# A change to a kernel

A Trainium2 kernel in raw Bass. Each change is traced through the code before it is run; then its result is given, and at the end why.

## The inputs

From the reference program:

~~~python
D_MODEL = 1024
BATCH = 1
SEQ = 512
DEPTH = 2
DEC_BATCH = 8
DEC_SEQ = 8
PAST_LEN = 1024
PAGE_SIZE = 128
HEAD_DIM = 64
C_A = D_MODEL // 2
H_B = (D_MODEL // 2) // HEAD_DIM
C_B = H_B * HEAD_DIM
CONV_W = 31
H_C = D_MODEL // HEAD_DIM
KV_C = H_C // 4
H_IDX = 8
D_IDX = 64
TOPK_MAX = 256
Q_BLOCK = 128
N_GROUPS = 4
E_PER_GROUP = 4
N_EXPERTS = N_GROUPS * E_PER_GROUP
D_FF_E = D_MODEL // 2
TOP_K_INNER = 2
ROPE_THETA = 10000.0
RMS_EPS = 1e-6
LN_EPS = 1e-5
N_EVEN = (DEPTH + 1) // 2
N_ODD = DEPTH // 2
IN_EVEN = 2 * C_A + 3 * C_B + H_B
IN_ODD = H_C * HEAD_DIM + 2 * KV_C * HEAD_DIM + H_IDX * D_IDX + D_IDX + H_IDX
kernel_name = 'hybrid_conv_fox_dsa_hmoe_step'
~~~

The reference program's inputs, by name, type and shape:

~~~text
x_prompt: float32 [1, 512, 1024]
x_sample: float32 [8, 8, 1024]
state_conv: float32 [1, 8, 30, 512]
cache_fox_k: float32 [1, 80, 128, 8, 64]
cache_fox_v: float32 [1, 80, 128, 8, 64]
cache_fox_logf: float32 [1, 80, 128, 8]
cache_dsa_k: float32 [1, 80, 128, 4, 64]
cache_dsa_v: float32 [1, 80, 128, 4, 64]
cache_dsa_kidx: float32 [1, 80, 128, 64]
page_table: int32 [8, 8]
norm_mix_even: float32 [1, 1024]
w_in_even: float32 [1, 1024, 2568]
b_forget: float32 [1, 8]
w_dw: float32 [1, 31, 512]
b_dw: float32 [1, 512]
ln_conv_g: float32 [1, 512]
ln_conv_b: float32 [1, 512]
w_out_even: float32 [1, 1024, 1024]
norm_mix_odd: float32 [1, 1024]
w_in_odd: float32 [1, 1024, 2120]
w_out_odd: float32 [1, 1024, 1024]
norm_ffn: float32 [2, 1024]
w_group: float32 [2, 1024, 4]
b_group: float32 [2, 4]
w_router: float32 [2, 1024, 16]
b_router: float32 [2, 16]
w_gate: float32 [2, 16, 1024, 512]
w_up: float32 [2, 16, 1024, 512]
w_down: float32 [2, 16, 512, 1024]
norm_final: float32 [1024]
~~~

## The kernel

This version passes the check below. Parts that the changes do not touch are left out, as marked.

~~~python
from contextlib import ExitStack
import numpy as np
import concourse.bass as bass
from concourse import mybir
F32 = mybir.dt.float32
F16 = mybir.dt.float16
U32 = mybir.dt.uint32
I32 = mybir.dt.int32
ALU = mybir.AluOpType
ACT = mybir.ActivationFunctionType
X = mybir.AxisListType.X
D = 1024
SEQ = 512
NS = 8
DS = 8
NSAMP = NS * DS
TOK = SEQ + NSAMP
NT = 5
# ... lines 19 to 30 left out
DC = D // 128
# ... lines 32 to 72 left out
def rows(t):
    return 128 if t < 4 else NSAMP
REGIONS = {}
_at = 0
for _n, _w in (("H", NT * D), ("XT", DC * TOK), ("RING", RING * 4096), ("CR", 8192), ("A3", NT * 512),
               ("QT", 8 * TOK), ("X", 8640), ("WORK", 5120), ("IDENT", 128), ("SMALL", 168), ("ROPE", 320),
               ("CAUS", 512), ("ROUT", 320), ("ONES", 128), ("MISC", 480)):
    REGIONS[_n] = _at
    _at += _w
ARENA = _at
SHARED = (
    (GROUPS, "gate_mm up_mm down_mm silu hid ht_mm ht_ev y_ev"),
    (NE, "xgt xg_used"),
    (10, "out_mm out_add"),
# ... lines 87 to 92 stand in the diff
    (16, "xgx s_mm pt_a pt_v rsum pv rb_mm rb_ev o_ev"),
    (24, "ps_turned"),
    (32, "sb exp p_turned"),
    (64, "vnew"),
    (128, "xg weights"),
# ... lines 98 to 102 left out
    at = 0
# ... lines 104 to 109 left out
def trunk(nc, a, o):
    ctx = ExitStack()
    arena = ctx.enter_context(nc.sbuf_tensor("arena", [128, ARENA], F32))
    psum = ctx.enter_context(nc.psum_tensor("banks", [128, 4096], F32))
# ... lines 114 to 122 left out
    def S(name):
        name = split(name)[0]
        if name not in sems:
            sems[name] = ctx.enter_context(nc.semaphore(name))
        return sems[name]
    def upto(name, value):
        return value + split(name)[1]
    def past(value):
        return not isinstance(value, int) or value > 0
    def at(region, off, width, p0=0, p1=128):
        c = REGIONS[region] + off
        return arena[p0:p1, c:c + width]
    def bank(b, c0=0, c1=512, p0=0, p1=128):
        return psum[p0:p1, 512 * b + c0:512 * b + c1]
    def g3(ap, n):
        return ap.rearrange("p (n w) -> p n w", n=n)
    def bc_last(ap, n):
        return ap.unsqueeze(len(ap.shape)).broadcast_to(list(ap.shape) + [n])
    def bc_mid(ap, n):
        return ap.unsqueeze(1).broadcast_to([ap.shape[0], n] + list(ap.shape[1:]))
    h = g3(at("H", 0, NT * D), NT)
    xt = g3(at("XT", 0, DC * TOK), DC)
    ring = [at("RING", 4096 * i, 4096) for i in range(RING)]
    ident = at("IDENT", 0, 128)
# ... lines 147 to 153 left out
    wrout = [g3(at("ROUT", 160 * i, 160), DC) for i in range(2)]
    mean_m = at("ONES", 0, 128)
    k_new_odd = g3(at("ONES", 0, 128), 2)
    before16 = at("MISC", 0, 64).bitcast(F16)
    ones16 = at("MISC", 64, 64).bitcast(F16)
    slot16 = at("MISC", 128, 64).bitcast(F16)
    tokid16 = at("MISC", 192, 3).bitcast(F16)
    bvec = at("MISC", 196, 48)
    ssq = at("MISC", 244, 5)
    rstd = at("MISC", 250, 5)
    mx = at("MISC", 460, 4)
    nmx = at("MISC", 464, 2)
    esum = at("MISC", 256, 4)
    rsum = at("MISC", 260, 4)
    esum_s = at("MISC", 466, 2)
    rsum_s = at("MISC", 264, 2)
    idxc = [at("MISC", 266 + i, 1).bitcast(U32) for i in range(2)]
    lft = g3(at("MISC", 268, 40), NT)
    max8 = at("MISC", 308, 8)
    wis = g3(at("MISC", 316, 40), NT)
    wcol = at("MISC", 356, 4)
    new_mask = at("MISC", 364, 8, 64, 128)
    pages = at("MISC", 372, NS * NPG, 0, 1).bitcast(I32)
# ... lines 177 to 183 stand in the diff
    A1 = g3(at("CR", NT * 1024, NT * 512), NT)
    A2 = g3(at("WORK", 0, NT * 512), NT)
    A3 = g3(at("A3", 0, NT * 512), NT)
    tail_odd = g3(at("CR", 7680, NT * 72), NT)
    qt = g3(at("QT", 0, 8 * TOK), 8)
# ... lines 189 to 220 left out
    wtail = [g3(at("WORK", 3072, 8 * w), DC) for w in (32, TAIL[1])]
    tail_t = at("QT", 0, TOK)
# ... lines 223 to 240 left out
    def rt_buf(off, width):
        return at("WORK", 4096 + off, width)
# ... lines 243 to 246 left out
    xgt = [g3(at("X", 2048 + 1280 * i, 1280), DC) for i in range(2)]
    y2 = [at("X", 5632, 512), at("X", 6144, 512), at("QT", 4096, 512), at("XT", 4096, 512)]
    sil2, hid2, ht2 = [[at("X", c + 256 * i, 256) for i in range(2)] for c in (6656, 7168, 7680)]
    yout = at("X", 4608, 1024)
    sil = at("X", 5632, 512)
    hid = g3(at("X", 6144, 512), 4)
    ybuf = [at("CR", 1024 * i, 1024) for i in range(8)] + [at("X", 1024 * i, 1024) for i in range(2)]
    lfa = g3(at("WORK", 3648, 512), NPG)
# ... lines 255 to 260 stand in the diff
    logits = g3(rt_buf(66, 100), NT)
    wts = rt_buf(166, 2 * NT)
    oh_both = g3(rt_buf(256, 160), 2)
    oh = [g3(rt_buf(256 + 80 * i, 80), NT) for i in range(2)]
    rtmp = [rt_buf(416 + 80 * i, 80) for i in range(4)]
    sm = [rt_buf(736 + 20 * i, 20) for i in range(8)]
    rowf = rtmp[2][:, 20:20 + 2 * NT]
    pick4 = rt_buf(900, 20)
    num16 = rt_buf(920, 16)
# ... lines 270 to 276 left out
    ranked_b = at("QT", 0, 257, 0, 64)
# ... lines 278 to 280 left out
    k_idx = [at("QT", 1024 * i, 1024) for i in range(NS // 2)]
# ... lines 282 to 290 left out
    wi_d = nc.dram_tensor("wi_scratch", (NSAMP, HI), F32, kind="Internal").ap()
    TILES = [(t, 128 * t, 128 * t + rows(t)) for t in range(NT)]
# ... lines 293 to 311 left out
    def h_ready(eng, n, t):
        if n == 0:
            eng.wait_ge(S(f"x_in_{min(t, 2)}"), 16 if t < 2 else 48)
        elif n % 2:
            eng.wait_ge(S(f"out_add{n // 2}"), upto(f"out_add{n // 2}", 5 + t + 1))
# ... lines 317 to 339 left out
    def _(sp):
# ... lines 341 to 345 left out
        def tokens(t):
            src = a["x_prompt"][128 * t:128 * t + 128, :] if t < 4 else a["x_sample"]
            sp.dma_start(h[0:rows(t), t, :], src).then_inc(S(f"x_in_{min(t, 2)}"), 16)
        tokens(0)
        sp.dma_start(ident, a["ident"]).then_inc(S("c_ident"), 16)
# ... lines 351 to 356 left out
        sp.dma_start(wtail[0][:, :, 0:TAIL[0]], g3(a["wtail0"], DC)).then_inc(S("c_late"), 16)
# ... lines 358 to 360 left out
        sp.dma_start(at("MISC", 0, 195), a["misc"]).then_inc(S("c_misc"), 16)
        sp.dma_start(at("ROUT", 0, 320), a["wrouter"]).then_inc(S("c_misc"), 16)
# ... lines 363 to 413 left out
        def weights(l, s, i, src):
            sp.dma_start(slots[l][s % 2][i], src).then_inc(S(f"weights{l}_{3 * (s % 2) + i}"), 16)
# ... lines 416 to 431 left out
        def experts(l):
# ... lines 433 to 439 left out
            first_weights(l, 0, 1)
            if l == 0:
                index_keys(24, 50)
            sp.wait_ge(S(f"out_mm{l}"), upto(f"out_mm{l}", 10))
# ... lines 444 to 450 stand in the diff
            sp.wait_ge(S(f"ranked{l}"), upto(f"ranked{l}", 1))
            for s in range(2, NE):
                k = sp.value_load(block_i[0:1, s:s + 1], min_val=0, max_val=3 * NE - 3)
                for i, name in enumerate((f"gate_mm{l}", f"up_mm{l}", f"down_mm{l}")):
# ... lines 455 to 464 left out
        def spilled(l):
            b = first_block(l, "moe")
            def turn(i):
# ... lines 468 to 476 left out
            further_rounds(sp, turn)
# ... lines 478 to 525 left out
        for t, c0, c1 in TILES:
            sp.wait_ge(S("y_ready"), t + 1)
            dst = o["y_prompt"][0, c0:c1, :] if t < 4 else o["y_sample"].rearrange("s j d -> (s j) d")
            sp.dma_start(dst, yfin[t][0:rows(t), :]).then_inc(S("y_out"), 16)
        sp.wait_ge(S("y_out"), 16 * NT)
    @block.gpsimd
    def _(pool):
        pool.memset(wtail[0], 0.0).then_inc(S("pads"), 1)
        for i in (0, 2):
            pool.memset(tick[i], 0.0).then_inc(S("pads"), 1)
# ... lines 536 to 541 left out
        def both(names, buf, c0, c1, axes, sem):
            pool.dma_start(o[names + "_prompt"].rearrange(axes[0], p=128), buf[:, 0:4, c0:c1]).then_inc(S(sem), 16)
            pool.dma_start(o[names + "_sample"].rearrange(axes[1]), buf[0:NSAMP, 4, c0:c1]).then_inc(S(sem), 16)
# ... lines 545 to 580 left out
        def norm_rows(l):
            for t, c0, c1 in TILES:
                pool.wait_ge(S(f"hn{2 * l + 1}"), upto(f"hn{2 * l + 1}", t + 1))
                pool.dma_start(hn_d[c0:c1, :], hn[t % 2][0:rows(t), :]).then_inc(S(f"hn_out{l}_{t % 2}"), 16)
        def after_wait(cell):
            return pool.tensor_tensor(cell, cell, cell, ALU.mult)
        def tables(l):
# ... lines 588 to 602 left out
            pool.memset(logits[:, :, :], 0.0).then_inc(S(f"tables{l}"), 1)
# ... lines 604 to 620 left out
        def spilled(l):
            pool.wait_ge(S(f"turns{l}"), upto(f"turns{l}", 1))
            pool.wait_ge(S(f"xg_used{l}"), upto(f"xg_used{l}", NE))
            def turn(n):
                pool.wait_ge(S(f"general{l}_"), n * TURN + STEPS["token"])
                after_wait(tick[2]).then_inc(S(f"general{l}_"), 1)
# ... lines 627 to 629 left out
                after_wait(tick[2]).then_inc(S(f"general{l}_"), 1)
            further_rounds(pool, turn)
        def combine(l):
# ... lines 633 to 635 left out
            for t in range(NT):
                for k in range(2):
                    i = 2 * t + k
                    pool.indirect_dma_start(ybuf[i][0:rows(t), :], None, y_d,
                                            bass.IndirectOffsetOnAxis(row_u[0:rows(t), NT * k + t:NT * k + t + 1], 0))\
# ... lines 641 to 647 left out
        pool.dma_start(wi_d, tail_odd[0:NSAMP, 4, 64:72]).then_inc(S("wi_out"), 16)
# ... lines 649 to 652 left out
        pool.dma_start(o["dsa_kidx_sample"].rearrange("a s j d -> (a s j) d"),
                       tail_odd[0:NSAMP, 4, 0:64])\
# ... lines 655 to 666 left out
    def _(pe):
        mm = pe.matmul
        def turn_h(n, t):
            pe.wait_ge(S(f"hn{n}"), upto(f"hn{n}", t + 1))
            if t - 1 > 0:
                pe.wait_ge(S(f"xt{n}"), upto(f"xt{n}", t - 1))
            for c in range(DC):
                b = 4 + 2 * (t % 2) + c // 4
# ... lines 675 to 689 stand in the diff
                for i in range(2):
                    last = mm(bank(b, 0, 256, 64 * i, 64 * i + 64), x[:, c, SEQ:TOK], w[:, c, 256 * i:256 * i + 256],
                              start=(c == first), stop=(c == end))
            return last
        def project_even(after):
            pe.wait_ge(S("c_ident"), 16)
            turn_h(0, 0)
            for b in range(NBLK[0]):
                k = first_block(0, "in") + b
                w = g3(ring[k % RING], DC)
                for t, c0, c1 in TILES:
# ... lines 701 to 709 left out
                    for c in range(DC if t < 4 else 0):
                        last = mm(bank(job % 4), xt[:, c, c0:c1], w[:, c, :], start=(c == 0), stop=(c == DC - 1))
                    if t == 4:
                        last = halves(job % 4, xt, w)
                    last.then_inc(S("proj_mm0"), 1)
                    after(job)
        def project_odd(beside):
            turn_h(2, 0)
            for t, c0, c1 in TILES:
# ... lines 719 to 723 left out
                for c in range(DC):
                    last = mm(bank(2, TAIL[1] * t, TAIL[1] * (t + 1), 0, rows(t)), xt[:, c, c0:c1], wtail[1][:, c, :],
                              start=(c == 0), stop=(c == DC - 1))
            last.then_inc(S("tail_mm1"), 1)
            for job in range(20):
                b, (t, c0, c1) = 3 - job // 5, TILES[INDEX_TILES[job] if job < 5 else job % 5]
# ... lines 730 to 734 left out
                w = g3(ring[k % RING], DC)
                for c in range(DC):
                    if t < 4:
                        last = mm(bank(job % 2), xt[:, c, c0:c1], w[:, c, :], start=(c == 0), stop=(c == DC - 1))
                    for i in range(2 if t == 4 else 0):
                        last = mm(bank(job % 2, 0, 256, 64 * i, 64 * i + 64), xt[:, c, SEQ:TOK],
                                  w[:, c, 256 * i:256 * i + 256], start=(c == 0), stop=(c == DC - 1))
# ... lines 742 to 745 left out
        def turn(l, job, src):
            if job - 2 > 0:
                pe.wait_ge(S(f"turn_ev{l}"), upto(f"turn_ev{l}", job - 2))
            for i, piece in enumerate(src):
                r = piece.shape[0]
                last = pe.transpose(bank(5 + job % 3, 128 * i, 128 * i + r), piece, ident[0:r, 0:r])
            last.then_inc(S(f"turned{l}"), 1)
        def attend(l, q, k, v, qb, keys, new_k, bias, vals, chunks, strip):
            jobs, where, sample = ride(l)
            prs_l, pts_l = prs_m[l], pts_m[l]
            def scores(j):
# ... lines 757 to 760 left out
                for a in range(2):
                    last = mm(bank(a, 0, n), q(2 * p + a)[:, 128 * t:128 * t + 128], k(2 * p + a)[:, 0:n], start=True,
                              stop=(l == 1))
                if l == 0:
                    for a in range(2):
                        c = 64 * a + 2 * p + a
                        last = mm(bank(a, 0, n), ident[64 * a:64 * a + 64, c:c + 1].broadcast_to([64, 128]),
                                  ckp[64 * a:64 * a + 64, 0:n], start=False, stop=True)
                last.then_inc(S(f"s_mm{l}"), 1)
            def turn_probs(j, turned):
# ... lines 771 to 777 left out
                for a in range(2):
                    for kt in range(where(j)[1] + 1):
                        last = pe.transpose(bank(2 + a, 128 * kt, 128 * kt + 128),
                                            sbp[j % 2][a][:, 128 * kt:128 * kt + 128], ident)
# ... lines 782 to 822 left out
            def turn_s(s, turned):
# ... lines 824 to 834 left out
                pe.transpose(bank(7, 8, 136, 0, 8), prs_l[s % 2][:, 1024:LK], ident).then_inc(S(f"ps_turned{l}"), 1)
# ... lines 836 to 849 left out
            def turn_o(s):
                pe.wait_ge(S(f"osum{l}"), upto(f"osum{l}", s + 1))
                pe.transpose(bank(7, 264, 392), o2, ident).then_inc(S(f"o_turned{l}"), 1)
# ... lines 853 to 907 left out
        def layer_mean(x):
            mm(bank(7), mean_m, x[:, 0:SEQ], start=True, stop=True)
            mm(bank(6, 0, 64), mean_m, x[:, SEQ:TOK], start=True, stop=True).then_inc(S("ln_mm"), 1)
        def out_project(l):
            pe.wait_ge(S(f"os_ev{l}"), upto(f"os_ev{l}", NS))
            pe.wait_ge(S(f"o_ev{l}"), upto(f"o_ev{l}", ride(l)[0]))
            def part(job, chunks, first, end):
                b, (t, c0, c1) = job // 5, TILES[job % 5]
                w = g3(ring[ring_of(first_block(l, "out") + b)], DC)
                for c in chunks if t < 4 else ():
                    last = mm(bank(out_bank(l, job)), xt[:, c, c0:c1], w[:, c, :], start=(c == first), stop=(c == end))
                if t == 4:
                    last = halves(out_bank(l, job), xt, w, chunks, first, end)
# ... lines 921 to 924 left out
            if l == 0:
                for job in range(6):
                    if job in (0, 5):
                        landed(job // 5)
                    part(job, range(4, DC), 4, 3)
# ... lines 930 to 936 left out
            for b in range(2):
                if l == 1:
                    landed(b)
                for t in range(NT):
# ... lines 941 to 945 left out
                    if l == 0 and job < 6:
                        last = part(job, range(4), 4, 3)
                    else:
                        last = part(job, range(DC), 0, DC - 1)
                    last.then_inc(S(f"out_mm{l}"), 1)
# ... lines 951 to 962 stand in the diff
            for t in range(NT):
                for s in range(t + 1):
                    mm(bank(1, NE * t, NE * t + NE), before16 if s == t else ones16, mask16[:, s, :],
                       start=(s == 0), stop=(s == t))
            for s in range(NT):
                last = mm(bank(2, 0, NE), ones16, mask16[:, s, :], start=(s == 0), stop=(s == NT - 1))
            last.then_inc(S(f"pos_mm{l}"), 1)
            pe.wait_ge(S(f"placed{l}"), upto(f"placed{l}", 1))
            for n in range(2 * NT):
                last = mm(bank(5, 0, NE), slot_of[:, n, :], tok_of[:, n, :], start=(n == 0), stop=(n == 2 * NT - 1))
            last.then_inc(S(f"list_mm{l}"), 1)
            pe.wait_ge(S(f"extra{l}"), upto(f"extra{l}", 1))
            for n in range(2 * NT):
                last = mm(bank(2, 16, 16 + NE, 0, 32), slot_x[:, n, :], tok_of[:, n, :], start=(n == 0),
                          stop=(n == 2 * NT - 1))
            last.then_inc(S(f"extra_mm{l}"), 1)
        def turn_x(l, s):
# ... lines 980 to 983 left out
            for c in range(DC):
                last = pe.transpose(bank(4 + 2 * par + c // 4, 128 * (c % 4), 128 * (c % 4) + n),
                                    xg[par][0:n, 128 * c:128 * c + 128], ident[0:n, 0:n])
            if UNITS[s] == 5:
                pe.wait_ge(S(f"xgx{l}"), upto(f"xgx{l}", 16))
                for c in range(DC):
                    last = pe.transpose(bank(6, 32 * c, 32 * c + 32), xg_x[:, 128 * c:128 * c + 128],
                                        ident[0:32, 0:32])
            last.then_inc(S(f"xg_used{l}"), 1)
        def features(b, w, x):
            for f in range(4):
                for c in range(DC):
                    last = mm(bank(b, 128 * f, 128 * f + 128), w[:, c, 128 * f:128 * f + 128], x[:, c, :],
                              start=(c == 0), stop=(c == DC - 1))
            return last
        def part_features(b, w, x, n):
            for c in range(DC):
                for j in range(128 // n):
                    last = mm(bank(b, 0, 4 * n, n * j, n * j + n), x[:, c, :], w[:, c, 4 * n * j:4 * n * j + 4 * n],
                              start=(c == 0), stop=(c == DC - 1))
            return last
        def experts(l):
# ... lines 1006 to 1008 left out
            def turn_hid(g):
                pe.wait_ge(S(f"hid{l}"), upto(f"hid{l}", g + 1))
                for i in range(PARTS[g][2] // 32):
                    last = pe.transpose(bank(1 + g % 2, 256 + 128 * i, 384 + 128 * i),
                                        hid2[g % 2][:, 128 * i:128 * i + 128], ident)
                last.then_inc(S(f"ht_mm{l}"), 1)
            def down(g):
# ... lines 1016 to 1022 left out
                for c in range(4):
                    j, i = divmod(c, n // 32)
                    for q in range(128 // n):
                        last = mm(bank(3, 0, 8 * n, n * q, n * q + n), ht2[g % 2][:, 128 * i + n * j:128 * i + n * j + n],
# ... lines 1027 to 1030 left out
            for g, (s, off, n) in enumerate(PARTS):
# ... lines 1032 to 1037 left out
                part_features(0, g3(slots[l][s % 2][0], DC), x, n).then_inc(S(f"gate_mm{l}"), 1)
# ... lines 1039 to 1046 left out
                part_features(1 + g % 2, g3(slots[l][s % 2][1], DC), x, n).then_inc(S(f"up_mm{l}"), 1)
# ... lines 1048 to 1053 left out
        def spilled(l):
            pe.wait_ge(S(f"turns{l}"), upto(f"turns{l}", 1))
            pe.wait_ge(S(f"y_ev{l}"), upto(f"y_ev{l}", GROUPS))
            def turn(n):
# ... lines 1058 to 1088 left out
        def turn_tail():
# ... lines 1090 to 1092 left out
            pe.transpose(bank(5, 0, 128, 0, 64), tail_t[:, SEQ:TOK], ident).then_inc(S("tail_mm0"), 1)
# ... lines 1094 to 1098 left out
        def sums_sample():
# ... lines 1100 to 1104 left out
            pe.transpose(bank(7, 0, 8, 0, 64), nlf, ident[0:8, 0:8]).then_inc(S("cum_mm"), 1)
# ... lines 1106 to 1170 left out
        def beside(at):
# ... lines 1172 to 1177 left out
            if h in (3, 5, 7, 9, 11):
# ... lines 1179 to 1181 left out
                turn_odd(2 + x, [A1[0:rows(t), t, 128 * i:128 * i + 128] for i in range(4)])
            if at == 9:
# ... lines 1184 to 1186 left out
                for p in range(4):
                    last = mm(bank(7, 8 * p, 8 * p + 8), qis[:, 128 * p:128 * p + 128], ki_new[:, 8 * p:8 * p + 8],
# ... lines 1189 to 1197 left out
            if at == 13:
                pe.wait_ge(S("relu_new"), 1)
                for p in range(4):
                    last = mm(bank(7, 32, 40, 64, 128), ohw[:, 56 - 16 * p:120 - 16 * p], rw_new[:, 8 * p:8 * p + 8],
# ... lines 1202 to 1209 left out
            if h in (15, 17, 19, 21, 23):
                t = (h - 15) // 2
                pe.wait_ge(S("k_roped"), 2 * t + 2)
                turn_odd(7 + t, [kdup[t % 2][0:rows(t), 128 * g:128 * g + 128] for g in range(4)])
            if h and h >= 25 and h % 2:
# ... lines 1215 to 1219 left out
                turn_odd(12 + n, [A0[0:rows(t), t, 512 * b + 128 * i:512 * b + 128 * i + 128] for i in range(4)])
# ... lines 1221 to 1236 left out
    def _(act):
        af = act.activation
        def norm(n):
            def square(t):
# ... lines 1241 to 1243 left out
                af(junk[0:rows(t), :], h[0:rows(t), t, :], ACT.Square, accum_out=ssq[0:rows(t), t:t + 1])\
                    .then_inc(S(f"sq{n}"), 1)
            def root(t):
                act.wait_ge(S(f"ms{n}"), upto(f"ms{n}", t + 1))
                cell = rstd[0:rows(t), t:t + 1]
                af(cell, cell, ACT.Sqrt).then_inc(S(f"root{n}"), 1)
            def scaled(t):
# ... lines 1251 to 1253 left out
                af(hn[t % 2][0:rows(t), :], h[0:rows(t), t, :], ACT.Copy, scale=rstd[0:rows(t), t:t + 1])\
# ... lines 1255 to 1257 left out
            af(tick[0], tick[0], ACT.Sqrt)
# ... lines 1259 to 1264 left out
                        scaled(t - 1)
                else:
                    root(t)
            if n in (2, 4):
# ... lines 1269 to 1274 stand in the diff
                act.wait_ge(S("pads"), 9)
                act.wait_ge(S("c_even"), 48)
            act.wait_ge(S("turned0"), job + 1)
            src = g3(bank(5 + job % 3), 4)[:, :, 0:rows(t)]
            if kind == 0 and t < 4:
                dst = ucp[:, :, 30 + 128 * t:158 + 128 * t]
            elif kind == 0:
                dst = ucs[:, :, :].rearrange("p c (s w) -> p c s w", s=NS)[:, :, :, 30:38]
                src = src.rearrange("p c (s i) -> p c s i", s=NS)
            else:
                dst = qt[:, 4 * kind - 4:4 * kind, 128 * t:128 * t + rows(t)]
            af(dst, src, ACT.Copy).then_inc(S("turn_ev0"), 1)
        def project_even():
            for job in range(5 * NBLK[0]):
                b, t = job // 5, job % 5
                dst, f, sc = ((A0[:, t, 0:512], ACT.Copy, 1.0), (A0[:, t, 512:1024], ACT.Sigmoid, 1.0),
                              (A1[:, t, :], ACT.Copy, 0.125), (A2[:, t, :], ACT.Copy, 1.0),
                              (A3[:, t, :], ACT.Copy, 1.0))[b]
# ... lines 1293 to 1295 left out
                if t < 4:
                    last = af(dst, bank(job % 4), f, scale=sc)
                for i in range(2 if t == 4 else 0):
                    last = af(dst[0:NSAMP, 256 * i:256 * i + 256], bank(job % 4, 0, 256, 64 * i, 64 * i + 64), f, scale=sc)
                last.then_inc(S("proj_ev0"), 1)
                if job == 4:
                    act.wait_ge(S("tail_mm0"), 1)
                    af(tail_t[:, 0:SEQ], bank(4), ACT.Copy).then_inc(S("tail_ev0"), 1)
                    af(tail_t[:, SEQ:TOK], bank(5, 0, NSAMP), ACT.Copy).then_inc(S("tail_ev0"), 1)
                for t in U_TURNS.get(job, ()):
                    turned(t)
                if job == 10:
                    act.wait_ge(S("lf_dve"), 1)
                    af(lf_tmp[0], lf_tmp[0], ACT.Exp).then_inc(S("lf_act"), 1)
                    act.wait_ge(S("lf_dve"), 2)
                    af(lf_tmp[0], lf_tmp[0], ACT.Ln).then_inc(S("lf_act"), 1)
                if 12 <= job < 22:
                    turned(job - 7)
        def project_odd(beside):
            act.wait_ge(S("tail_mm1"), upto("tail_mm1", 1))
            w = TAIL[1]
            af(tail_odd[:, 0:4, :], g3(bank(2, 0, 4 * w), 4), ACT.Copy).then_inc(S("tail_ev1"), 1)
            af(tail_odd[0:NSAMP, 4, :], bank(2, 4 * w, 5 * w, 0, NSAMP), ACT.Copy).then_inc(S("tail_ev1"), 1)
            for job in range(20):
                b, t = 3 - job // 5, INDEX_TILES[job] if job < 5 else job % 5
                dst, sc = ((A0[:, t, 0:512], 0.125), (A0[:, t, 512:1024], 0.125), (A3[:, t, :], 1.0),
# ... lines 1322 to 1325 left out
                if t < 4:
                    last = af(dst, bank(job % 2), ACT.Copy, scale=sc)
                for i in range(2 if t == 4 else 0):
                    last = af(dst[0:NSAMP, 256 * i:256 * i + 256], bank(job % 2, 0, 256, 64 * i, 64 * i + 64), ACT.Copy,
# ... lines 1330 to 1332 left out
        def attend(l, chunk0, nch):
            jobs, where, sample = ride(l)
            prs_l, pts_l = prs_m[l], pts_m[l]
            def exps(j):
# ... lines 1337 to 1339 left out
                for a in range(2):
                    x, c = sbp[j % 2][a][:, 0:n], 2 * (j % 2) + a
                    act.wait_ge(S(f"sb{l}"), upto(f"sb{l}", 2 * j + a + 1))
                    af(x, x, ACT.Exp, bias=mx[:, c:c + 1], scale=-1.0, accum_out=esum[:, c:c + 1])\
                        .then_inc(S(f"exp{l}"), 1)
            def probs(j):
# ... lines 1346 to 1349 left out
                af(ptp[j % 2][0][:, 0:n], bank(2, 0, n), ACT.Copy).then_inc(S(f"pt_a{l}"), 1)
                if l == 1:
                    act.wait_ge(S("p_turned1"), upto("p_turned1", 2 * j + 2))
                    af(ptp[j % 2][1][:, 0:n], bank(3, 0, n), ACT.Copy).then_inc(S("pt_v1"), 1)
            def spread(j):
# ... lines 1355 to 1357 left out
                af(rbp[j % 2], bank(4, 256, 384), ACT.Copy).then_inc(S(f"rb_ev{l}"), 1)
            def exp_s(s):
# ... lines 1360 to 1363 left out
                af(prs_l[s % 2], psum[:, 2560:2560 + LK], ACT.Exp, bias=nmx[:, s % 2:s % 2 + 1],
                   accum_out=esum_s[:, s % 2:s % 2 + 1]).then_inc(S(f"exp_s{l}"), 1)
            def probs_s(s):
# ... lines 1367 to 1369 left out
                af(pts_l[:, 0:512], bank(2), ACT.Copy)
                af(pts_l[0:8, 1024:1152], bank(7, 8, 136, 0, 8), ACT.Copy).then_inc(S(f"pts_a{l}"), 1)
            def out_s(s):
                act.wait_ge(S(f"o_turned{l}"), upto(f"o_turned{l}", s + 1))
                for par in range(2):
                    if l == 0:
                        src = g3(bank(7, 264, 392, 64 * par, 64 * par + 64), 4)[:, :, 0:2 * DS]
                        src = src.rearrange("p c (a q) -> p c a q", a=2)
                        last = af(xt[64 * par:64 * par + 64, chunk0:chunk0 + nch, SEQ + 8 * s:SEQ + 8 * s + 8],
                                  src[:, :, par, :], ACT.Copy)
                    else:
                        for half in range(2):
                            src = g3(bank(7, 264, 392, 64 * half, 64 * half + 64), 2)[:, :, 32 * half:32 * half + 32]
                            src = src.rearrange("p c (m a q) -> p c m a q", a=2, q=DS)
                            dst = xt[64 * par:64 * par + 64, 0:8, SEQ + 8 * s:SEQ + 8 * s + 8]
                            dst = dst.rearrange("p (c h m) q -> p c h m q", c=2, h=2)
                            last = af(dst[:, :, half, :, :], src[:, :, :, par, :], ACT.Copy)
# ... lines 1387 to 1414 left out
        def route(l):
            act.wait_ge(S(f"route_dve{l}"), upto(f"route_dve{l}", 1))
            af(sm[0], sm[0], ACT.Exp).then_inc(S(f"route_act{l}"), 1)
            act.wait_ge(S(f"route_dve{l}"), upto(f"route_dve{l}", 2))
            af(sm[4][:, 0:NT], sm[4][:, 0:NT], ACT.Exp).then_inc(S(f"route_act{l}"), 1)
        def experts(l):
            def store(g):
# ... lines 1422 to 1426 left out
                af(y2[i][:, 0:8 * n], bank(3, 0, 8 * n), ACT.Copy).then_inc(S(f"y_ev{l}"), 1)
# ... lines 1428 to 1431 left out
            for g, (s, off, n) in enumerate(PARTS):
# ... lines 1433 to 1435 left out
                af(sil2[g % 2][:, 0:4 * n], bank(0, 0, 4 * n), ACT.Silu).then_inc(S(f"silu{l}"), 1)
# ... lines 1437 to 1439 left out
        def spilled(l):
# ... lines 1441 to 1443 left out
            def turn(n):
                act.wait_ge(S(f"general{l}_"), n * TURN + STEPS["gate_up"])
                af(sil, bank(0), ACT.Silu).then_inc(S(f"general{l}_"), 1)
                act.wait_ge(S(f"general{l}_"), n * TURN + STEPS["down"])
                af(yout, psum[:, 2048:3072], ACT.Copy).then_inc(S(f"general{l}_"), 1)
                act.wait_ge(S(f"general{l}_"), n * TURN + STEPS["copied"])
                act.dma_start(y_d[bass.ds(n * CAP + NROWS, CAP), :], yout).then_inc(S(f"general{l}_"), 16)
            further_rounds(act, turn)
        norm(0)
        project_even()
        attend(0, 4, 4)
        af(tick[0], tick[0], ACT.Sqrt)
        act.wait_ge(S("ln_var"), 1)
        af(lnv, lnv, ACT.Sqrt).then_inc(S("ln_root"), 1)
        act.wait_ge(S("ln_done"), 1)
# ... lines 1459 to 1464 stand in the diff
        norm(2)
        def beside(at):
            h = at // 2 if at % 2 else None
            def turned(n, dst):
                act.wait_ge(S("turned1"), upto("turned1", n + 1))
                r = dst.shape[-1]
                src = bank(3 - n % 2, 0, r) if len(dst.shape) == 2 else g3(bank(3 - n % 2), 4)[:, :, 0:r]
                af(dst, src, ACT.Copy).then_inc(S("turn_ev1"), 1)
            def cols(t):
                return slice(128 * t, 128 * t + rows(t))
# ... lines 1475 to 1480 left out
            if 16 <= at < 28:
                for e in (2 * (at - 16), 2 * (at - 16) + 1):
# ... lines 1483 to 1486 left out
                    af(relu[e % 4][:, 0:n], bank(4 + 2 * (m % 2) + e % 2, 0, n), ACT.Relu).then_inc(S("relu"), 1)
# ... lines 1488 to 1492 left out
                t, b = n % 5, 1 - n // 5
                turned(12 + n, qt[:, 4 * b:4 * b + 4, cols(t)])
        project_odd(beside)
        beside(83)
# ... lines 1497 to 1502 stand in the diff
        norm(4)
    @block.vector
    def _(dve):
        v = dve
# ... lines 1507 to 1510 left out
        def tt(out, x, y, op):
            return v.tensor_tensor(out, x, y, op)
# ... lines 1513 to 1515 left out
        def mean_square(n, t):
            dve.wait_ge(S(f"sq{n}"), upto(f"sq{n}", t + 1))
            v.tensor_scalar(rstd[0:rows(t), t:t + 1], ssq[0:rows(t), t:t + 1], 1.0 / D, 1e-6, ALU.mult, ALU.add)\
                .then_inc(S(f"ms{n}"), 1)
        def inverse_root(n, t):
            dve.wait_ge(S(f"root{n}"), upto(f"root{n}", t + 1))
            step(v.reciprocal(rstd[0:rows(t), t:t + 1], rstd[0:rows(t), t:t + 1]))
        def normed(n, t):
# ... lines 1524 to 1528 left out
            v.tensor_scalar(hn[t % 2][0:rows(t), :], h[0:rows(t), t, :], rstd[0:rows(t), t:t + 1], None, ALU.mult)\
                .then_inc(S(f"hn{n}"), 1)
        def to_xt(n, t):
            dve.wait_ge(S(f"hn_t{n}"), upto(f"hn_t{n}", t + 1))
            for k in range(2):
                src = g3(bank(4 + 2 * (t % 2) + k), 4)[:, :, 0:rows(t)]
                last = tt(xt[:, 4 * k:4 * k + 4, 128 * t:128 * t + rows(t)], src,
                          bc_last(gain[n][:, 4 * k:4 * k + 4], rows(t)), ALU.mult)
            last.then_inc(S(f"xt{n}"), 1)
        def attend(l, chunk0, bias, beside=None):
# ... lines 1539 to 1563 left out
            def out(j):
# ... lines 1565 to 1567 left out
                tt(xt[:, chunk0 + p, 128 * t:128 * t + 128], bank(4, 0, 128), rbp[j % 2], ALU.mult)\
# ... lines 1569 to 1626 left out
                v.tensor_scalar(work, work, NEG, None, ALU.mult).then_inc(S("dve_chain"), 1)
# ... lines 1628 to 1661 left out
        def out_project(l):
            for job in range(10):
                b, t = job // 5, job % 5
                dve.wait_ge(S(f"out_mm{l}"), upto(f"out_mm{l}", job + 1))
                if t < 4:
                    dst = h[:, t, 512 * b:512 * b + 512]
                    last = tt(dst, dst, bank(out_bank(l, job)), ALU.add)
                for i in range(2 if t == 4 else 0):
                    dst = h[0:NSAMP, 4, 512 * b + 256 * i:512 * b + 256 * i + 256]
                    last = tt(dst, dst, bank(out_bank(l, job), 0, 256, 64 * i, 64 * i + 64), ALU.add)
                last.then_inc(S(f"out_add{l}"), 1)
# ... lines 1673 to 1682 left out
            v.tensor_reduce(top, vals, X, ALU.max).then_inc(S("dve_chain"), 1)
# ... lines 1684 to 1688 left out
            v.tensor_reduce(sm[7][:, 0:NT], tmp, X, ALU.max).then_inc(S("dve_chain"), 1)
            dve.wait_ge(S("dve_chain"), chained())
            tt(hot, tmp, bc_last(sm[7][:, 0:NT], 4), ALU.is_equal).then_inc(S("dve_chain"), 1)
            dve.wait_ge(S("dve_chain"), chained())
        def route(l):
# ... lines 1694 to 1701 stand in the diff
            first_max(glog, ghot, g3(sm[3], NT), gtop)
            v.memset(ghot[64:128, 4, :], 0.0).then_inc(S("dve_chain"), 1)
            dve.wait_ge(S("dve_chain"), chained())
            tt(g3(sm[0], NT), glog, bc_last(gtop, 4), ALU.subtract).then_inc(S(f"route_dve{l}"), 1)
            r4 = rtmp[0].rearrange("p (t g j) -> p t g j", t=NT, g=NG)
# ... lines 1707 to 1726 left out
            v.tensor_reduce(sm[2][:, 0:NT], g3(sm[0], NT), X, ALU.add).then_inc(S("dve_chain"), 1)
# ... lines 1728 to 1731 left out
            v.tensor_scalar(sm[3][:, 0:NT], sm[4][:, 0:NT], 1.0, None, ALU.add).then_inc(S("dve_chain"), 1)
# ... lines 1733 to 1744 left out
            some = rt_buf(416, 2 * NT * NE)
            step(tt(g3(some, 2), oh_both, bc_mid(at("A3", 2456, NT * NE), 2), ALU.mult))
            step(v.tensor_reduce(pos_of, some.rearrange("p (n e) -> p n e", e=NE), X, ALU.add))
            tt(slot_of, bc_mid(slot16, 2 * NT), bc_last(pos_of, 128), ALU.is_equal).then_inc(S(f"placed{l}"), 1)
            step(v.tensor_scalar(pos_x, pos_of, -float(CAP), None, ALU.add))
            tt(slot_x, bc_mid(slot16[:, 0:32], 2 * NT), bc_last(pos_x, 32), ALU.is_equal).then_inc(S(f"extra{l}"), 1)
            step(v.scalar_tensor_tensor(out=key, in0=cnt, scalar=16.0, in1=kofs, op0=ALU.mult, op1=ALU.add))
            step(tt(g3(square, NE), bc_mid(key, NE), bc_last(key, NE), ALU.is_gt))
# ... lines 1753 to 1756 left out
            step(tt(chosen, bc_mid(rank, NE), bc_last(rho, NE), ALU.is_equal))
            step(tt(g3(square, NE), chosen, bc_mid(blocks, NE), ALU.mult))
            step(v.tensor_reduce(block_f, g3(square, NE), X, ALU.add))
            v.tensor_copy(block_i, block_f[0:1, :]).then_inc(S(f"ranked{l}"), 1)
        def list_order(l):
            some = square[:, 0:(NE - 2) ** 2].rearrange("p (s e) -> p s e", e=NE - 2)
            step(tt(some, chosen[:, 2:NE, 2:NE], bc_mid(tok_f[:, 2:NE], NE - 2), ALU.mult))
# ... lines 1764 to 1769 left out
        def row_bases(l):
            by_expert = chosen.rearrange("p s e -> p e s")
            for dst, src in ((cap_e, caps), (base_e, bases)):
                step(tt(g3(square, NE), by_expert, bc_mid(src, NE), ALU.mult))
                step(v.tensor_reduce(dst, g3(square, NE), X, ALU.add))
        def row_keys(l):
            for k in range(2):
                rk = g3(rtmp[k], NT)
                step(tt(rk, pos, bc_mid(num16, NT), ALU.add))
# ... lines 1779 to 1819 left out
        def experts(l):
            def inputs(s):
                dve.wait_ge(S(f"xg_used{l}"), upto(f"xg_used{l}", s + 1))
                xgt_evac(l, s % 2, 4 + 2 * (s % 2), min(32 * UNITS[s], 128), None if UNITS[s] == 5 else f"xgt{l}")
                if UNITS[s] == 5:
                    tt(xgt[s % 2][:, :, 128:160], g3(bank(6, 0, 256), DC), bc_last(gain[2 * l + 1], 32), ALU.mult)\
# ... lines 1826 to 1834 left out
            for g, (s, off, n) in enumerate(PARTS):
# ... lines 1836 to 1852 left out
        def spilled(l):
            def turn(n):
# ... lines 1855 to 1867 left out
            further_rounds(dve, turn)
        def combine_tile(l, t):
            hv = h[0:rows(t), t, :]
            if t > 0:
                dve.wait_ge(S(f"yb{l}_{t}"), upto(f"yb{l}_{t}", 32))
            for k in range(2):
# ... lines 1874 to 1878 left out
                ins = v.scalar_tensor_tensor(out=hv, in0=ybuf[i][0:rows(t), :],
                                             scalar=wts[0:rows(t), NT * k + t:NT * k + t + 1], in1=hv,
# ... lines 1881 to 1884 left out
        def combine(l):
            n = 2 * l + 2
            for t in range(NT + 2):
# ... lines 1888 to 1893 left out
                if 1 <= t <= NT and l == 0:
                    dve.wait_ge(S("root2"), upto("root2", t))
                    cell = rstd[0:rows(t - 1), t - 1:t]
# ... lines 1897 to 1899 left out
        def final(t):
# ... lines 1901 to 1903 left out
            v.scalar_tensor_tensor(out=yfin[t][0:rows(t), :], in0=h[0:rows(t), t, :],
                                   scalar=rstd[0:rows(t), t:t + 1], in1=fin_g[0:rows(t), :], op0=ALU.mult,
                                   op1=ALU.mult).then_inc(S("y_ready"), 1)
        dve.wait_ge(S("c_small"), 16)
        for t in range(NT):
            mean_square(0, t)
            normed(0, t)
# ... lines 1911 to 1916 stand in the diff
        dve.wait_ge(S("tail_mm0"), 2)
        v.tensor_reduce(x3[1][:, 0:4, :], bank(4).rearrange("p (t j r) -> p t r j", t=4, j=4)[:, :, 0:TAIL[0], :], X,
                        ALU.add)
        step(v.tensor_reduce(x3[1][0:NSAMP, 4, :],
                             bank(5, 0, 128, 0, 64).rearrange("p (j r) -> p r j", j=4)[:, 0:TAIL[0], :], X, ALU.add))
        step(tt(x3[1], x3[1], bc_mid(bvec[:, 0:8], NT), ALU.add))
# ... lines 1923 to 1930 left out
        for t in range(NT):
            dve.wait_ge(S("proj_ev0"), 5 + t + 1)
            tt(A0[0:rows(t), t, 0:512], A0[0:rows(t), t, 0:512], A0[0:rows(t), t, 512:1024], ALU.mult)\
# ... lines 1934 to 1980 left out
        def over_chunks(dst, prompt, sample, sem, tmp):
            tt(g3(tmp[:, 0:1024], 2), prompt[:, 0:2, :], prompt[:, 2:4, :], ALU.add)
            step(tt(g3(tmp[:, 1024:1152], 2), sample[:, 0:2, :], sample[:, 2:4, :], ALU.add))
            tt(dst[:, 0:SEQ], tmp[:, 0:512], tmp[:, 512:1024], ALU.add)
            tt(dst[:, SEQ:TOK], tmp[:, 1024:1088], tmp[:, 1088:1152], ALU.add).then_inc(S(sem), 1)
        def layer_norm():
# ... lines 1987 to 1990 left out
            tt(conv_p, conv_p, bc_mid(bank(7), 4), ALU.subtract)
            step(tt(conv_s, conv_s, bc_mid(bank(6, 0, 64), 4), ALU.subtract))
# ... lines 1993 to 2000 left out
            tt(xt[:, 0:4, 0:SEQ], conv_p, bc_mid(lnv[:, 0:SEQ], 4), ALU.mult)
            tt(xt[:, 0:4, SEQ:TOK], conv_s, bc_mid(lnv[:, SEQ:TOK], 4), ALU.mult).then_inc(S("ln_done"), 1)
# ... lines 2003 to 2021 left out
        def rotate_heads(x, heads, t, sem, value):
            r = rows(t)
            rotate(x.rearrange("p (h d) -> p h d", h=heads), bc_mid(rope[0:r, t, 0:32], heads),
                   bc_mid(rope[0:r, t, 32:64], heads), sem, value)
# ... lines 2026 to 2077 left out
        v.tensor_copy(g3(idup[0:NSAMP, 4, :], 2), bc_mid(tail_odd[0:NSAMP, 4, 0:64], 2)).then_inc(S("i_roped"), 1)
# ... lines 2079 to 2087 left out
        v.tensor_scalar(wcol, wcol, float(HI) ** -0.5, None, ALU.mult).then_inc(S("dve_chain"), 1)
# ... lines 2089 to 2221 left out
def layout(inp):
# ... lines 2223 to 2239 left out
    bv = np.concatenate([a["b_forget"][0], a["b_group"][0], a["b_router"][0], a["b_group"][1], a["b_router"][1]])
# ... lines 2241 to 2275 left out
~~~

## The check

Each version is built for the chip and then run in the instruction-level simulator with its race detector on. The run must end, and the outputs must be finite and agree with the reference within bounds. A version can fail by a data race, a semaphore race, a deadlock, NaN or inf, wrong values, a read of memory that it has not written, or a refusal by the build. The simulator fills memory that was never written with NaN and refuses most reads of bytes that still belong to an earlier tile.

## Change 1, to the kernel above

~~~diff
--- before.py
+++ after.py
@@ -87,6 +87,7 @@
     (NT, "hn hn_t xt sq ms root combined"),
     (1, "route_mm mask pos_mm placed extra list_mm ranked tables extra_mm turns row_u qbd"),
     (2, "tail_mm tail_ev route_dve route_act tok"),
+    (3, "route_t route_ev"),
     (5 * NBLK[0], "proj_mm proj_ev"),
     (15, "turned turn_ev"),
     (8, "keys_used scored nmx_s exp_s pts_a pts_v pv_s osum o_turned os_ev"),
@@ -177,7 +178,8 @@
     spill_base = at("A3", 2376, 16)
     spill_used = at("A3", 2392, 16, 0, 1).bitcast(I32)
     spill_block = at("A3", 2408, 16, 0, 1).bitcast(I32)
-    tick = [at("MISC", 440 + i, 1, 0, 1) for i in range(3)]
+    tick = [at("MISC", 468 + i, 1, 0, 1) for i in range(3)]
+    fold = at("MISC", 436, 20)
     A0 = g3(at("CR", 0, NT * 1024), NT)
     conv_p = A0[:, 0:4, 512:1024]
     conv_s = g3(A0[:, 0, 0:256], 4)
@@ -255,6 +257,7 @@
     nlf = at("WORK", 4160, 64, 0, 8)
     fin_g = at("ROPE", 0, 1024)
     yfin = [at("X", 2048 + 1024 * i, 1024) for i in range(NT)]
+    part_logits = [at("QT", 4096 + 128 * t, 128) for t in range(4)] + [rt_buf(956, NSAMP)]
     tok_u = rt_buf(936, NE + 1).bitcast(U32)
     row_u = rt_buf(16, 2 * NT).bitcast(U32)
     mask16 = g3(rt_buf(26, 40).bitcast(F16), NT)
@@ -444,7 +447,7 @@
             first_weights(l, 0, 2)
             if l == 0:
                 index_keys(50, 58)
-            sp.wait_ge(S(f"route_mm{l}"), upto(f"route_mm{l}", 1))
+            sp.wait_ge(S(f"route_t{l}"), upto(f"route_t{l}", 3))
             first_weights(l, 1, 2)
             if l == 0:
                 index_keys(58, NS * NPG)
@@ -675,15 +678,28 @@
                 last = pe.transpose(bank(b, 128 * (c % 4), 128 * (c % 4) + rows(t)),
                                     hn[t % 2][0:rows(t), 128 * c:128 * c + 128], ident[0:rows(t), 0:rows(t)])
             last.then_inc(S(f"hn_t{n}"), 1)
-        def route_tile(l, t):
+        def route_strips(l, t):
             if t == 0:
                 pe.wait_ge(S("c_misc"), 16 * 6)
                 pe.wait_ge(S(f"out_add{l}"), upto(f"out_add{l}", 7))
+            if t == 4:
+                pe.wait_ge(S(f"out_add{l}"), upto(f"out_add{l}", 9))
             pe.wait_ge(S(f"xt{2 * l + 1}"), upto(f"xt{2 * l + 1}", t + 1))
+            b, c0 = (2, 128 * t) if t < 4 else (0, 0)
             for c in range(DC):
-                last = mm(bank(2, 20 * t, 20 * t + 20, 0, rows(t)), xt[:, c, 128 * t:128 * t + rows(t)],
-                          wrout[l][:, c, :], start=(c == 0), stop=(c == DC - 1))
-            if t == NT - 1:
+                j, n = c % 4, 32 if c < 4 else 20
+                last = mm(bank(b, c0, c0 + rows(t), 32 * j, 32 * j + n), at("ROUT", 160 * l + 20 * c, n),
+                          xt[:, c, 128 * t:128 * t + rows(t)], start=(c < 4), stop=(c >= 4))
+            if t >= 2:
+                last.then_inc(S(f"route_t{l}"), 1)
+        def route_folds(l, tiles, turn):
+            pe.wait_ge(S(f"route_ev{l}"), upto(f"route_ev{l}", turn))
+            if turn == 1:
+                pe.wait_ge(S("fold"), 1)
+                pe.wait_ge(S(f"out_add{l}"), upto(f"out_add{l}", 9))
+            for t in tiles:
+                last = mm(bank(0, 128 + 20 * t, 148 + 20 * t, 0, rows(t)), part_logits[t], fold, start=True, stop=True)
+            if turn == 3:
                 last.then_inc(S(f"route_mm{l}"), 1)
         def halves(b, x, w, chunks=range(DC), first=0, end=DC - 1):
             for c in chunks:
@@ -951,12 +967,15 @@
                     if b == 1 and t >= 2:
                         turn_h(2 * l + 1, t - 2)
                     if b == 1 and t >= 3:
-                        route_tile(l, t - 3)
+                        route_strips(l, t - 3)
             turn_h(2 * l + 1, 3)
-            route_tile(l, 2)
+            route_strips(l, 2)
             turn_h(2 * l + 1, 4)
-            route_tile(l, 3)
-            route_tile(l, 4)
+            route_strips(l, 3)
+            route_folds(l, (0, 1, 2), 1)
+            route_strips(l, 4)
+            route_folds(l, (3,), 2)
+            route_folds(l, (4,), 3)
         def route(l):
             pe.wait_ge(S(f"out_add{l}"), upto(f"out_add{l}", 10))
             pe.wait_ge(S(f"mask{l}"), upto(f"mask{l}", 1))
@@ -1269,6 +1288,13 @@
                 root(NT - 1)
             if n == 2:
                 scaled(NT - 1)
+        def route_parts(l):
+            af(tick[2], tick[2], ACT.Exp)
+            for i, (t0, n) in enumerate(((0, 384), (3, 128), (4, NSAMP))):
+                act.wait_ge(S(f"route_t{l}"), upto(f"route_t{l}", i + 1))
+                src = bank(2, 128 * t0, 128 * t0 + n) if i < 2 else bank(0, 0, n)
+                dst = at("QT", 4096 + 128 * t0, n) if i < 2 else part_logits[4]
+                af(dst, src, ACT.Copy).then_inc(S(f"route_ev{l}"), 1)
         def turned(job):
             kind, t = job // 5, job % 5
             if job == 0:
@@ -1459,6 +1485,7 @@
         for c in range(4):
             af(xt[:, c, :], xt[:, c, :], ACT.Silu, bias=lnb[:, c:c + 1], scale=lng[:, c:c + 1]).then_inc(S("a_out"), 1)
         norm(1)
+        route_parts(0)
         route(0)
         experts(0)
         spilled(0)
@@ -1497,6 +1524,7 @@
         beside(87)
         attend(1, 0, 8)
         norm(3)
+        route_parts(1)
         route(1)
         experts(1)
         spilled(1)
@@ -1694,8 +1722,8 @@
             dve.wait_ge(S(f"tables{l}"), upto(f"tables{l}", 1))
             dve.wait_ge(S(f"route_mm{l}"), upto(f"route_mm{l}", 1))
             bv = bvec[:, 8 + 20 * l:28 + 20 * l]
-            tt(logits[:, 0:4, :], g3(bank(2, 0, 80), 4), bc_mid(bv, 4), ALU.add)
-            tt(logits[0:64, 4, :], bank(2, 80, 100, 0, 64), bv[0:64], ALU.add).then_inc(S("dve_chain"), 1)
+            tt(logits[:, 0:4, :], g3(bank(0, 128, 208), 4), bc_mid(bv, 4), ALU.add)
+            tt(logits[0:64, 4, :], bank(0, 208, 228, 0, 64), bv[0:64], ALU.add).then_inc(S("dve_chain"), 1)
             dve.wait_ge(S("dve_chain"), chained())
             glog, elog = logits[:, :, 0:4], logits[:, :, 4:20].rearrange("p t (g j) -> p t g j", g=NG)
             ghot, gtop = g3(sm[1], NT), sm[2][:, 0:NT]
@@ -1911,6 +1939,8 @@
             if t:
                 to_xt(0, t - 1)
         to_xt(0, NT - 1)
+        dve.wait_ge(S("c_ident"), 16)
+        v.tensor_reduce(fold, g3(ident, 4).rearrange("p j r -> p r j")[:, 0:20, :], X, ALU.add).then_inc(S("fold"), 1)
         x3 = [g3(lf_tmp[i], NT) for i in range(3)]
         dve.wait_ge(S("pads"), 9)
         dve.wait_ge(S("c_misc"), 16 * 6)
~~~

### Trace

1. The hunks, in order.
- SHARED gains `route_t` and `route_ev`, 3 counts a layer.
- `tick` moves from MISC 440..442 to 468..470; new `fold` is MISC 436..455.
- `part_logits`: QT 4096..4607 for t=0..3, WORK 5052..5115 for t=4.
- SP waits `route_t`>=3 in place of `route_mm`>=1 before `first_weights(l, 1, 2)`.
- `route_strips` writes bank 2 (t<4) or bank 0 (t=4) by partition strips; `route_folds` writes bank 0, columns 128..227.
- The PE call order in `out_project` changes.
- ACT `route_parts`: an Exp on `tick[2]` and three PSUM copies, called after `norm(1)` and `norm(3)`.
- DVE `route` reads bank 0 instead of bank 2.
- DVE writes `fold` from `ident` and increments `fold`.

2. Layout. MISC holds 480 columns. `mx` is 460..463, `nmx` 464..465, `esum_s` 466..467, so `tick` at 468..470 meets no printed name. `fold` begins where `pages` ends if NPG=1024/128=8 (372+64=436). QT is 8*576=4608 wide and 4096+512=4608 fits exactly. WORK: 4096+956+64=5116<=5120; `tok_u` ends at 936+17=953. No region grows.

3. Strip arithmetic. Old `wrout[l][:, c, :]` is ROUT column 160l+20c, width 20. Now it is lhsT [128, n] with rhs `xt` [128, rows], output n partitions from 32j. For c=0..3: n=32, start, partitions 0-31, 32-63, 64-95, 96-127. For c=4..7: n=20, accumulating onto partitions 32j..32j+19. Rows r<20 of strip j hold chunk j plus chunk j+4. Rows 20..31 hold the next chunk's weights times the wrong `xt` chunk, finite values. Widest read: l=1, c=3, columns 220..251; c=7 reads 300..319, inside the 320 columns loaded under `c_misc`. Start partitions 0/32/64/96 are legal column tiles.

4. Do the start flags destroy a partial sum? The Trainium skill, PSUM — Partial Sum Buffer, says a first matmul clears the written-bits of its bank on its own quadrants only, and leaves data alone. Within one t, the four starts hit four quadrants, and c=4..7 follow before tile t+1 starts. Tile 1's starts clear tile 0's bits after tile 0 is finished; its data stay in columns 0..127. In bank 0, folds (0,1,2) write columns 128..187, `route_strips(l, 4)` writes 0..63, fold 3 188..207, fold 4 208..227. Each fold is a single start/stop matmul, so no open group loses bits.

5. The fold. `g3(ident, 4)` is [p, j, r] with column 32j+r; the sum over j for r<20 gives fold[p, r]=1 when p mod 32 = r. The matmul gives out[token, r] = sum over j of strip j row r, all eight chunks. Rows 20..31 are multiplied by 0 and are finite, since all 128 partitions were written by the n=32 matmuls. DVE reads `bank(0, 128, 208)` as 4×20 and `bank(0, 208, 228, 0, 64)`, matching 128+20t. `fold` is written after `wait_ge(S("c_ident"), 16)` and read after `pe.wait_ge(S("fold"), 1)`, which stays satisfied for l=1.

6. Counts. `route_t` increments at t=2,3,4: 3, the SHARED constant. `route_ev` increments three times. ACT i=0 waits 1 and reads bank 2 columns 0..383; i=1 waits 2, columns 384..511; i=2 waits 3, bank 0 columns 0..63. PE waits `route_ev` 1, 2, 3. Each semaphore has one incrementing engine. PE order: strips 0,1,2, `turn_h` 4, strips 3, folds turn 1, strips 4, folds turn 2, turn 3. ACT reaches `route_parts` after `norm`, which needs `out_add` and DVE only; `out_mm` job 10 precedes strips 2. No cycle shows in the printed lines.

7. Is bank 2 read by ACT while PE writes it? ACT's first copy, `af(dst, src, ACT.Copy)` with `src = bank(2, 0, 384)`, all 128 partitions, is released by `route_t`=1, the last matmul of strips 2. PE then runs `turn_h(2l+1, 4)` and `route_strips(l, 3)`, whose only wait is `pe.wait_ge(S(f"xt{2l+1}"), ... 4)`; `turn_h` waits on `hn`>=5 and `xt`>=3. `route_strips(l, 3)` writes `bank(2, 384, 512)` on all four quadrants. The first wait on `route_ev` stands in `route_folds(l, (0, 1, 2), 1)`, after strips 3. An indirect order would need `xt`=4 or `hn`=5 to follow ACT's copy; those come from DVE's `to_xt` and `normed`, which follow ACT's `root`, earlier than `route_parts`. No printed DVE line waits on `route_ev`. In the other direction, the copy waits for `route_t`>=1 only, and strips 3 raise it to 2. The columns are disjoint, but the same skill page states that two engines in one bank and quadrant collide whether or not the columns differ. The ACT read of bank 2 and the PE write of strips 3 are unordered.

8. Bank 0. Strips 4 wait `out_add`>=9 (job 8 added); folds turn 1 wait the same. `out_bank` is left out, so which job uses bank 0 cannot be settled. ACT i=2 reads `bank(0, 0, 64)` after `route_t`=3. PE next runs `route_folds(l, (3,), 2)`, waiting only `route_ev`>=2, and writes `bank(0, 188, 208)` on all quadrants. `route_ev`=2 comes from copy i=1, which precedes copy i=2, so fold 3 and copy i=2 are released together. This is a second unordered pair in one bank. Fold 4 waits `route_ev`>=3 and is ordered. DVE reads after `route_mm`, the last fold, and matmuls complete in order.

9. Bank 2, copy i=1: released by `route_t`=2; the next PE write of bank 2 is in `route`, after the wait `route_ev`>=3. Closed by that wait.

10. `tick[2]`. Pool clears only `for i in (0, 2)`, which covers `tick[2]`, under `pads`; ACT has waited `pads`>=9 in `turned`. Each pool turn squares it twice and ACT takes Exp once a layer: 1 for l=0, e for l=1, later squared a number of times set by left-out rounds. Pool's use in `spilled` follows `xg_used`, which follows PE's wait on `route_ev`, raised by later ACT instructions.

11. QT 4096.. held `qt` chunk 7; its readers precede `out_mm`, hence `route_t`. `y2[2]` reuses it later on ACT. The SP wait on `route_t`>=3 follows the last PE read of `xt` in strips 4, the same point `route_mm` marked before; the body of `first_weights` is left out.

12. Weighing. Values, shapes and counts are consistent, and no build refusal or deadlock follows from the printed lines. Steps 7 and 8 each give a PE write and an ACT read in one PSUM bank and quadrant with no semaphore between them, present on every schedule as a missing order. The first met is in layer 0: strips 3 into bank 2 against the copy of columns 0..383. The forecast is a data race by PSUM bank conflict.

Verdict before the run: it fails with a data race (chance of passing: 22 in 100).

### Result

The version failed with a data race.

~~~text
PsumBankConflict: PSUM bank conflict (core 0): PE WRITE(banks) and the earlier Activation READ(banks) both use PSUM bank 2, partitions 0-31, and nothing orders them: the earlier instruction is Activation instruction #183 and engine PE is only synchronized with Activation instructions through #181.
Prior Instruction I-15021 : ACT Activation wait:S[route_t]>=1 out=[dt.float32@arena_set+36864:[[53192, 128], [1, 384]]] in=[dt.float32@banks_set+1024:[[4096, 128], [1, 384]], 0, 1, 0] func=ActivationFunctionType.Copy  update:S[route_ev]++1
Current Instruction I-8317 :  PE Matmult wait:S[xt]>=9 out=[dt.float32@banks_set+1408:[[4096, 32], [1, 128]]] in=[dt.float32@arena_set+5504:[[53192, 128], [1, 128]], dt.float32@arena_set+52264:[[53192, 128], [1, 32]]] start_tensor_calc=True stop_tensor_calc=False tile_size=(128, 32) tile_position=(0, 0) 
~~~

## Trying a fix

Step 7 found it: PE's I-8317, after `xt`>=9, starts strips 3 in bank 2 while Activation #183 copies 384 columns. Step 8's bank 0 pair is the same slip. Strips 3 need `route_ev`>=1 beforehand, fold 3 needs `route_ev`>=3; bank moves would risk left-out users.

~~~diff
--- before.py
+++ after.py
@@ -683,4 +683,6 @@
                 pe.wait_ge(S("c_misc"), 16 * 6)
                 pe.wait_ge(S(f"out_add{l}"), upto(f"out_add{l}", 7))
+            if t == 3:
+                pe.wait_ge(S(f"route_ev{l}"), upto(f"route_ev{l}", 1))
             if t == 4:
                 pe.wait_ge(S(f"out_add{l}"), upto(f"out_add{l}", 9))
@@ -975,6 +977,5 @@
             route_folds(l, (0, 1, 2), 1)
             route_strips(l, 4)
-            route_folds(l, (3,), 2)
-            route_folds(l, (4,), 3)
+            route_folds(l, (3, 4), 3)
         def route(l):
             pe.wait_ge(S(f"out_add{l}"), upto(f"out_add{l}", 10))
~~~

Both PE writes now follow the ACT copy of their bank. The new wait closes no cycle: `turn_h` of tile 4 already needs `hn` from ACT's last root, and the first copy needs only strips 2. The third copy needs only strips 4. Counts stay at three a layer. What remains is a hidden second fault, in `tick[2]`, the reused columns or the left-out `out_bank`. Chance of passing: 82 in 100.

The patched version passed the check.

The pass bears out that the new order for strips 3 and fold 3 is enough, not run on a chip. The patch cures the fault and keeps the strip layout; it gives up the overlap of strips 3 with the first copy and of fold 3 with the third. The fold 3 hunk was not tested alone. That `hn` waits for ACT's last root rests on left-out lines of `normed`. No further place shows in printed lines.

## Why change 1 failed

The rule that decides the case is in the Trainium skill, PSUM — Partial Sum Buffer: two engines in one bank and quadrant must be ordered, even on disjoint columns. That page measures a collision error and wrong read data, so an overlap would harm a chip (not run). Before the change DVE alone read these logits, after `route_mm`, raised by the last tile.

The trace in hindsight. Step 7 decided it, and step 12 ranked its pair first. Step 6 has a slip: "`out_mm` job 10" does not exist; jobs run 0 to 9 and the last raises the count to 10. Step 8's bank 0 pair follows from the code, but the failing run stopped before it; the patched version orders it too, so no run showed it alone. Steps 2 (NPG=8), 6 (`norm`'s waits), 8 (`out_bank`), 10 (round count) and 11 (`first_weights`) rested on left-out lines.

To carry over. When a change lets ACT or DVE start copying part of a PSUM bank before PE has finished with that bank, list every PE write to the same bank and quadrant between the releasing increment and PE's next wait, direct or through another engine, on that copy's end. Disjoint columns do not separate them; a different bank or quadrant, or a wait, does.
